# A change to a kernel

A Trainium2 kernel in raw Bass. Each change is traced through the code before it is run; then its result is given, and at the end why.

## The inputs

From the reference program:

~~~python
D_MODEL = 1024
BATCH = 1
SEQ = 512
DEPTH = 2
CHUNK = 64
HEAD_DIM = 64
ATT_HEADS = 6
ATT_WIDTH = ATT_HEADS * HEAD_DIM
ATT_LEFT_CHUNKS = 8
ATT_BAND = (ATT_LEFT_CHUNKS + 1) * CHUNK
REL_CLIP = 128
CONV_WIDTH = D_MODEL // 4
CONV_KERNEL = 31
RET_HEADS = 6
RET_WIDTH = RET_HEADS * HEAD_DIM
D_MIX = ATT_WIDTH + CONV_WIDTH + RET_WIDTH
D_IN = 3 * ATT_WIDTH + 2 * CONV_WIDTH + 4 * RET_WIDTH
SPLITS = (ATT_WIDTH, 2 * ATT_WIDTH, 3 * ATT_WIDTH,
          3 * ATT_WIDTH + 2 * CONV_WIDTH,
          3 * ATT_WIDTH + 2 * CONV_WIDTH + RET_WIDTH,
          3 * ATT_WIDTH + 2 * CONV_WIDTH + 2 * RET_WIDTH,
          3 * ATT_WIDTH + 2 * CONV_WIDTH + 3 * RET_WIDTH)
D_FF = 4 * D_MODEL
ROPE_BASE = 10000.0
EPS = 1e-6
NEG_INF = -1e30
DEPTH_2 = 1
ATTN_PATTERNS = ((128, 1), (512, 4), (2048, 16))
N_PATTERNS = 3
HEADS_PER_PATTERN = 4
N_ATTN_HEADS = N_PATTERNS * HEADS_PER_PATTERN
ATTN_WIDTH = N_ATTN_HEADS * HEAD_DIM
Q_BLOCK = 128
REL_BUCKETS = 32
def setup_inputs(seed=0):
    out = dict(first_inputs(seed))
    for name, value in second_inputs(seed + 1).items():
        if name != "x":
            out[name + "_2"] = value
    return out
def setup_inputs(seed=0):
    import zlib
    import numpy as np
    out = dict(_drawn_inputs(seed))
    spreads = {}
    factors = {'norm_mlp_pre': 3.026,
     'norm_mlp_post': 3.213,
     'conv_ln_g': 3.414,
     'conv_ln_b': 3.704,
     'ffn1_norm_2': 8.0,
     'mix_norm_2': 8.0,
     'ssm_a_re_2': 64.0,
     'ssm_a_im_2': 58.008,
     'ssm_log_dt_2': 64.0,
     'ssm_b_re_2': 64.0,
     'ssm_b_im_2': 64.0,
     'ssm_c_re_2': 64.0,
     'ssm_c_im_2': 64.0,
     'rel_table_2': 2.776,
     'mem_norm_2': 8.0,
     'ffn2_norm_2': 24.754,
     'final_norm_2': 8.006}
    for name, (base, spread) in spreads.items():
        noise = np.random.default_rng([zlib.crc32(name.encode()), seed]).standard_normal(out[name].shape)
        drawn = base * np.exp(spread * noise) if base else spread * noise
        out[name] = __import__('jax').numpy.asarray(drawn.astype(out[name].dtype))
    for name, factor in factors.items():
        out[name] = (out[name] * factor).astype(out[name].dtype)
    return out
~~~

## The kernel

This version passes the check below. Parts that the changes do not touch are left out, as marked.

~~~python
from contextlib import ExitStack
import concourse.bass as bass
import numpy as np
from concourse import mybir
F32 = mybir.dt.float32
F32R = mybir.dt.float32r
I32 = mybir.dt.int32
ALU = mybir.AluOpType
ACT = mybir.ActivationFunctionType
AX_X = mybir.AxisListType.X
P = 128
SEQ = 512
TOKT = SEQ // P
DM = 1024
KD = DM // P
DEPTH = 2
HD = 64
# ... lines 18 to 24 left out
CHUNK = 64
REL_CLIP = 128
D_FF = 4096
EPS = 1e-6
MASKED = -1e30
# ... lines 30 to 55 left out
    def __init__(self, rows, cols, w, kt, kind, src="", group=None, narrow=False):
        self.rows, self.cols, self.w, self.kt, self.kind, self.src = rows, cols, w, kt, kind, src
# ... lines 58 to 77 left out
        b.last = b.group is None or n + 1 == len(pieces) or pieces[n + 1].group != b.group
# ... lines 79 to 82 left out
        b.bank = 0 if b.narrow else 2 * (b.g % 2)
# ... lines 84 to 127 left out
    for half in range(2):
# ... lines 129 to 183 left out
def build(nc, ins, outs):
# ... lines 185 to 189 left out
    with ExitStack() as ctx:
        def at(name, shape, dt, kb):
            return nc.alloc_sbuf_tensor_at(name, shape, dt, offset=BASE + int(kb * 1024))
# ... lines 193 to 198 left out
        x_sb = at("x_sb", [P, KD, SEQ], F32, 48)
        h_hi = at("h_hi", [P, KD, SEQ], F32R, 64)
        h_lo = at("h_lo", [P, KD, SEQ], F32R, 80)
        FZ = 96
        OZ = FZ + 88
        out_sb = at("out_sb", [P, KD, SEQ], F32, OZ)
        CZ = OZ + 16
        fixed = at("fixed", [P, 4 * P], F32, CZ)
        ident, ones, head_ones, swap = [fixed[:, P * i:P * i + P] for i in range(4)]
        rs = at("rs", [P, SEQ], F32, CZ + 2)
# ... lines 209 to 246 left out
        bank = [ctx.enter_context(nc.psum_tensor(f"gemm{i}", [P, SEQ], F32)) for i in range(4)]
        s_ps = [ctx.enter_context(nc.psum_tensor(f"score{i}", [P, SEQ], F32)) for i in range(2)]
        t_ps = ctx.enter_context(nc.psum_tensor("turned", [P, SEQ], F32))
        o_ps = ctx.enter_context(nc.psum_tensor("mixed", [P, SEQ], F32))
# ... lines 251 to 262 left out
        S = {n: sem(n) for n in names}
# ... lines 264 to 266 left out
        def load_block(sp, b, t=ONCE):
# ... lines 268 to 301 left out
        def round_half(act, n, m):
# ... lines 303 to 306 left out
            act.activation(half_of(w_hi, b, m), half_of(w_raw, b, m),
                           ACT.Copy).then_inc(S["w_rounded"] if m else S["half_rounded"], 1)
        def rest_half(dve, n, m, halves):
# ... lines 310 to 312 left out
            else:
                dve.wait_ge(S["half_rounded"], halves)
            dve.tensor_tensor(half_of(w_lo, b, m), half_of(w_raw, b, m), half_of(w_hi, b, m).bitcast(F32),
                              ALU.subtract).then_inc(S["w_rest"] if m else S["half_rest"], 1)
        def product(pe, b, hi, lo, t=ONCE, ready=None, k0=None, width=SEQ, tokens=None, between=None, halfway=None, tile_ready=None, each=None):
# ... lines 318 to 321 left out
            for m in range(b.tiles):
                if b.first and b.need[m]:
                    pe.wait_ge(S["g_free"], t.t(b.need[m]))
                for k in range(b.kt):
# ... lines 326 to 339 left out
                    for j, (lhs, rhs) in enumerate(trio):
                        mm = pe.matmul(dst, lhs, rhs, start=b.first and k == 0 and j == 0,
# ... lines 342 to 344 left out
                    if each and k < b.kt - 1:
                        each(m, k)
                mm.then_inc(S["units"], 1)
                if each:
                    each(m, b.kt - 1)
# ... lines 350 to 353 left out
        def partial(pe, b, hi, lo, ks, ready=None):
# ... lines 355 to 357 left out
            for k in ks:
                if ready is not None:
                    pe.wait_ge(S["h_ready"], ready + k + 1)
                for m in range(b.tiles):
                    if k == 0 and b.need[m]:
                        pe.wait_ge(S["g_free"], b.need[m])
                    c = slice(m * P, (m + 1) * P)
                    dst = bank[b.bank + m][:]
                    pe.matmul(dst, wh[:, k, c], hi[:, k, :], start=k == 0, stop=False)
                    pe.matmul(dst, wh[:, k, c], lo[:, k, :], start=False, stop=False)
                    mm = pe.matmul(dst, wl[:, k, c], hi[:, k, :], start=False, stop=k == b.kt - 1)
                    if k == b.kt - 1:
                        mm.then_inc(S["units"], 1)
        def tile_of(b, m, width=SEQ):
            if b.kind == "feat":
                return bank[b.bank + m][:, 0:width]
            return bank[b.bank + m // 2][:, (m % 2) * 256:(m % 2) * 256 + b.w]
        def norm_squares(act, i, src, sq, wait=None, tiles=range(KD)):
            for k in tiles:
                if wait is not None:
                    act.wait_ge(wait[0], wait[1] + k + 1)
                act.activation(sq[:, k, :], src[:, k, :], ACT.Square).then_inc(S["squares"], 1)
        def norm_add(pe, i, sq, k, n=SEQ):
            pe.wait_ge(S["squares"], KD * (i - 1) + k + 1)
            mm = pe.matmul(o_ps[:, 0:n], ones[:], sq[:, k, :], start=k == 0, stop=k == KD - 1)
            if k == KD - 1:
                mm.then_inc(S["norm_sum"], 1)
        MEM_NORM = 2 + 4 * DEPTH
        def added_by(i):
            return (KD - 2) * (i if i < MEM_NORM else i - 1)
        def squares_added(pool, i, sq, stop=KD - 1):
            base = added_by(i) - (KD - 2)
            for k in range(1, stop):
                pool.wait_ge(S["squares"], KD * (i - 1) + k + 1)
                if k > 1:
                    pool.wait_ge(S["sq_added"], base + k - 1)
                pool.tensor_tensor(sq[:, 0, :], sq[:, 0, :], sq[:, k, :], ALU.add).then_inc(S["sq_added"], 1)
        def added_total(pe, i, sq):
            pe.wait_ge(S["sq_added"], added_by(i))
            pe.matmul(o_ps[:], ones[:], sq[:, 0, :], start=True, stop=False)
            norm_add(pe, i, sq, KD - 1)
        def norm_turn(pe, lay):
            pe.wait_ge(S["rs_ready"], 1 + 4 * lay)
            for q in range(TOKT):
                mm = pe.matmul(o_ps[:, q:q + 1], rs[0:1, P * q:P * q + P], ones[0:1, 0:1], start=True, stop=True)
            mm.then_inc(S["norm_turned"], 1)
        def log_and_exp(act):
            act.preload_act_table_set("natural_log_exp_and_others")
        def norm_rooted(act, i, n=SEQ):
            act.wait_ge(S["norm_sum"], i)
            act.activation(rs[:, 0:n], o_ps[:, 0:n], ACT.Ln, scale=1.0 / DM, bias=eps_c[:, 0:1]).then_inc(S["norm_log"], 1)
            act.wait_ge(S["norm_log"], i)
            act.activation(rs[:, 0:n], rs[:, 0:n], ACT.Exp, scale=-0.5).then_inc(S["rs_ready"], 1)
        def root_in_halves(act, i, p):
            act.wait_ge(S["norm_sum"], i)
            act.activation(rs[:, 0:HALF], o_ps[:, 0:HALF], ACT.Ln, scale=1.0 / DM, bias=eps_c[:, 0:1]).then_inc(S["log_half"], 1)
            act.wait_ge(S["log_half"], p + 1)
            act.activation(rs[:, 0:HALF], rs[:, 0:HALF], ACT.Exp, scale=-0.5).then_inc(S["rs_half"], 1)
            act.activation(rs[:, HALF:SEQ], o_ps[:, HALF:SEQ], ACT.Ln, scale=1.0 / DM, bias=eps_c[:, 0:1]).then_inc(S["norm_log"], 1)
            act.wait_ge(S["norm_log"], i)
            act.activation(rs[:, HALF:SEQ], rs[:, HALF:SEQ], ACT.Exp, scale=-0.5).then_inc(S["rs_ready"], 1)
        def norm_turned(dve, lay):
            dve.wait_ge(S["norm_turned"], lay + 1)
            dve.tensor_scalar(inverse, o_ps[:, 0:TOKT], 1.0, None, ALU.mult).then_inc(S["norm_inv"], 1)
        def norm_scale(dve, i, k, src, dst, gain, n=SEQ):
            if k == 0:
                dve.wait_ge(S["rs_ready"], i)
            dve.scalar_tensor_tensor(out=dst[:, k, :], in0=src[:, k, :], scalar=gain[:, k:k + 1], in1=rs[:, 0:n],
                                     op0=ALU.mult, op1=ALU.mult).then_inc(S["normed"], 1)
        def split_hi(act, j, src, wait_sem, wait_base, hi=h_hi, tiles=range(KD)):
            for k in tiles:
                act.wait_ge(wait_sem, wait_base + k + 1)
                act.activation(hi[:, k, :], src[:, k, :], ACT.Copy).then_inc(S["norm_hi"], 1)
        def pre_norm_dve(dve, i, j, gain, n=SEQ, src=x_sb, tmp=out_sb, hi=h_hi, lo=h_lo, tiles=range(KD + 1)):
# ... lines 432 to 438 left out
        def raw_hi(act, k, gain):
            act.activation(h_hi[:, k, :], x_sb[:, k, :], ACT.Copy, scale=gain[:, k:k + 1]).then_inc(S["norm_hi"], 1)
        def raw_rest(dve, j, k, gain):
            dve.wait_ge(S["norm_hi"], KD * j + k + 1)
            dve.scalar_tensor_tensor(out=h_lo[:, k, :], in0=x_sb[:, k, :], scalar=gain[:, k:k + 1],
                                     in1=h_hi[:, k, :].bitcast(F32), op0=ALU.mult,
                                     op1=ALU.subtract).then_inc(S["h_ready"], 1)
        def add_square(dve, i, k, sq):
            base = added_by(i) - (KD - 2)
            dve.wait_ge(S["squares"], KD * (i - 1) + k + 1)
            if k > 1:
                dve.wait_ge(S["sq_added"], base + k - 1)
            dve.tensor_tensor(sq[:, 0, :], sq[:, 0, :], sq[:, k, :], ALU.add).then_inc(S["sq_added"], 1)
        HALF = SEQ // 2
        def first_tile(dve, i, gain, normed, p):
            for c, root, value, scaled, added in (
                    (slice(0, HALF), S["rs_half"], p + 1, S["scaled_half"], S["x_half"]),
                    (slice(HALF, SEQ), S["rs_ready"], i, S["normed"], S["x_done"])):
# ... lines 457 to 460 left out
                dve.tensor_tensor(x_sb[:, 0, c], x_sb[:, 0, c], out_sb[:, 0, c], ALU.add).then_inc(added, 1)
            dve.wait_ge(S["x_half"], p + 1)
        def post_norm_dve(dve, i, gain, normed, j, next_gain, sq, p, copied=None):
            for k in range(KD):
# ... lines 465 to 472 left out
                dve.tensor_tensor(x_sb[:, k, :], x_sb[:, k, :], out_sb[:, k, :], ALU.add).then_inc(S["x_done"], 1)
# ... lines 474 to 476 left out
        def split_x(act, i, sq, gain, wait, tiles=range(KD)):
            for k in tiles:
                act.wait_ge(wait[0], wait[1] + k + 1)
                raw_hi(act, k, gain)
                act.activation(sq[:, k, :], x_sb[:, k, :], ACT.Square).then_inc(S["squares"], 1)
# ... lines 482 to 485 left out
        def opening(pe, pair, i, sq, ready, order=OPENING, turned=None):
            held = []
            for n, at in enumerate(order):
# ... lines 489 to 493 left out
                else:
# ... lines 495 to 512 left out
                    for b in held:
                        wh = view(w_hi, b)
                        for m in range(b.tiles):
                            mm = pe.matmul(bank[b.bank + m][:], wh[:, k, m * P:(m + 1) * P], h_lo[:, k, :],
# ... lines 517 to 547 left out
        W_OUT = 13
        UP = [17, 33]
# ... lines 550 to 650 left out
        def layer_tensor(pe, lay):
# ... lines 652 to 654 left out
            def layer_norm_mean(j):
                mat, tiles, _ = LN[j]
                for q, m in enumerate(tiles):
                    mm = pe.matmul(t_ps[:], mat[:], out_sb[:, m, :], start=q == 0, stop=q == len(tiles) - 1)
                mm.then_inc(S["ln_mean"], 1)
            def layer_norm_var(j):
                mat, tiles, _ = LN[j]
                pe.wait_ge(S["ln_sq_s"], cnt("ln_sq_s", sum(len(LN[q][1]) for q in range(j + 1))))
                for q, m in enumerate(tiles):
                    mm = pe.matmul(t_ps[:], mat[:], sq_tile(m), start=q == 0, stop=q == len(tiles) - 1)
# ... lines 665 to 677 left out
            def turn(s):
# ... lines 679 to 684 left out
                for j in range(q + 1):
                    mm = pe.transpose(t_ps[:, P * j:P * j + P], probs[:, s % 4, P * j:P * j + P], ident[:])
                mm.then_inc(S["turned_ps"], 1)
            def mix_two(s):
# ... lines 689 to 692 left out
                for j in range(q + 1):
                    for e in range(2):
                        mm = pe.matmul(o_ps[HD * e:HD * e + HD, P * q:P * q + P], value(HD * (h + e), j),
# ... lines 696 to 754 left out
            def pair_var(j):
                pe.wait_ge(S["ln_sq_s"], cnt("ln_sq_s", 2 + j))
                for q in range(TOKT):
                    mm = pe.matmul(t_ps[:, 2 * q:2 * q + 2], sq_tile(4 + j)[:, P * q:P * q + P],
                                   head_ones[:, 0:P:HD], start=True, stop=True)
                mm.then_inc(S["ln_var"], 1)
            def pair_spread(j):
                pe.wait_ge(S["ret_inv"], cnt("ret_inv", j))
                for q in range(TOKT):
                    for head in range(2):
                        one = pair_inverse[:, 2 * q + head:2 * q + head + 1].broadcast_to([P, HD])
                        mm = pe.matmul(t_ps[HD * head:HD * head + HD, P * q:P * q + P], one, ident[:],
# ... lines 767 to 794 left out
            first, second = plan1[W_OUT], plan1[W_OUT + 1]
# ... lines 796 to 814 left out
            for half in range(2):
                first = plan1[UP[half]]
# ... lines 817 to 863 left out
        def layer_scalar(act, lay):
# ... lines 865 to 885 left out
            def layer_norm_root(j):
                act.wait_ge(S["ln_var"], cnt("ln_var", j + 1))
                to, src = (pair_inverse, t_ps[:, 0:2 * TOKT]) if j else (conv_rs, t_ps[:])
# ... lines 889 to 897 left out
            def exponents(i):
                if i < N_ATT:
                    q = att_steps[i][1]
                    act.wait_ge(S["maxed"], cnt("maxed", i + 1))
                    act.activation(probs[:, i % 4, 0:P * (q + 1)], probs[:, i % 4, 0:P * (q + 1)], ACT.Exp,
                                   bias=tiny[:, i % 4:i % 4 + 1],
                                   accum_out=tiny[:, 4 + i % 4:5 + i % 4]).then_inc(S["exped"], 1)
            def softmax(i):
# ... lines 906 to 915 left out
                if i >= 3 and (i - 2) % (2 * TOKT) == 0:
                    pair = (i - 2) // (2 * TOKT)
# ... lines 918 to 955 left out
            for q in range(2):
                act.wait_ge(S["ln_done"], cnt("ln_done", q + 1))
                act.activation(out_sb[:, 3 + q, :], out_sb[:, 3 + q, :], ACT.Silu, scale=ln_g[:, q:q + 1],
                               bias=ln_b[:, q:q + 1]).then_inc(S["act_own"], 1)
# ... lines 960 to 990 left out
                    act.activation(sq_f[:, k, :], tile_of(b, m), ACT.Square).then_inc(S["squares"], 1)
# ... lines 992 to 1010 left out
            first, second = plan1[UP[0]:UP[0] + 2]
# ... lines 1012 to 1045 left out
        def layer_vector(dve, lay, step):
# ... lines 1047 to 1195 left out
            dve.wait_ge(S["rs_ready"], N0 + 2)
            def activated(b, i, t, half):
# ... lines 1198 to 1203 left out
                for m in range(2):
                    at_tile = i * 4 + (2 * j + m)
                    dve.wait_ge(S["f_hi_s"], cnt("f_hi_s", 16 * half + i * 4 + (2 * j + m + 1)))
                    dve.tensor_tensor(f_lo[:, at_tile, :], tt[:, 2 * j + m, :],
                                      f_hi[:, at_tile, :].bitcast(F32), ALU.subtract).then_inc(S["f_ready"], 1)
            first, second = plan1[UP[0]:UP[0] + 2]
# ... lines 1210 to 1225 left out
            for b in plan1[DOWN[1]:DOWN[1] + 8]:
                ending = b.i == DOWN[1] + 7
                if b.last:
                    for m in range(2):
                        k = (b.i - DOWN[1]) // 2 * 2 + m
                        dve.wait_ge(S["units"], b.u0 + m + 1)
                        dve.tensor_tensor(out_sb[:, k, :], out_sb[:, k, :], tile_of(b, m),
# ... lines 1233 to 1247 left out
        v2 = at("v2", [P, TOKT, A2], F32, FZ + 48)
# ... lines 1249 to 1266 left out
        z_sin = at("z_sin", [P, 2, 2, SEQ], F32, 56)
        sp_ = at("state_par", [P, 24, STILES], F32, CZ + 5.5)
        t5a = at("t5a", [P, SLOTS, MEM], F32, FZ + 60)
# ... lines 1270 to 1276 stand in the diff
        low = at("low", [P, SEQ], F32, FZ + 86)
        rden = at("rden", [P, SEQ], F32, FZ + 88)
        ya = at("ya", [P, 2, SEQ], F32, FZ + 90)
# ... lines 1280 to 1288 left out
        keep1 = [rs[:], spare_bc[:]]
        keep2 = [rs[:], spare_x[:, 0, :], spare_x[:, 1, :], spare_end[:]]
        glu_b_t = [rs[:], spare_end[:]]
# ... lines 1292 to 1310 left out
        gains2 = {n: par2[:, 8 * i:8 * i + 8] for i, n in enumerate(("ffn1", "mem", "mix", "ffn2", "final"))}
        a_re, a_im, log_dt = (par2[:, 40 + 16 * i:56 + 16 * i] for i in range(3))
        ssm_d = par2[:, 88:92]
        names2 = ["mem_in", "bc_in", "time_in", "mat_zero", "mats", "turns_a", "turns_s", "fract", "fract_low", "phased",
                  "trig_s", "rotated", "summed", "scanned", "z_sin_s", "z_cos_s", "real_s", "x_kept_s", "x_back", "coef_a",
                  "coef_t", "bbar_s", "turned_b", "bt_s", "values_turned", "values_kept", "bu_ps", "bu_read", "state_s", "y_ps", "y_read", "y_s", "gelu_s",
# ... lines 1317 to 1323 stand in the diff
        n_proj = AT2["gate2"] - first_q
        slot_at = {}
        for s in range(STILES):
            slot_at[divmod((s * 2 * n_proj + STILES // 2) // STILES, 2)] = s
        def slot_of(b, m):
            half, left = divmod(m + 1, b.tiles // 2)
            return slot_at.get((b.i - first_q, half - 1)) if left == 0 else None
        flat_values = rs
# ... lines 1332 to 1356 left out
            h, g, i = steps2[s]
            return (P * (i - 1), 2 * P) if g == 0 and i else (P * i, P)
        def bias_of(s):
            h, g, i = steps2[s]
# ... lines 1361 to 1366 stand in the diff
                    for b in plan2[start:start + body]:
                        load_block(sp, b, Turn(i, dn=body))
            load_loop(0, 11, 2)
            load_loop(AT2["ffn1_down"], 4, 4)
# ... lines 1371 to 1380 left out
            sp.dma_start(x_kept, x_sb[:]).then_inc(S["x_kept_s"], 16)
# ... lines 1382 to 1397 left out
                    sp.wait_ge(S["y_s"], 4)
                    sp.dma_start(t5a[:], A["t5_near"]).then_inc(S["t5_in"], 16)
                    sp.dma_start(t5b[:], A["t5_far"]).then_inc(S["t5_in"], 16)
            for b in plan2[AT2["gate0"] + 3:AT2["ffn2_up"]]:
# ... lines 1402 to 1409 stand in the diff
        MIX_TILES = [range(0, 3), range(3, 5), range(5, KD)]
        def third_tensor(pe):
            cnt = counts(DEPTH)
            N0 = 1 + 4 * DEPTH
            def ffn(name, g_base, i0, sq, ready, order=OPENING):
# ... lines 1415 to 1419 left out
                for i in range(2):
                    for b in plan2[down:down + 8]:
                        product(pe, b, g_hi, g_lo, Turn(i, dn=8, du=16, dt=4),
                                tile_ready=(S["g2_s"], g_base) if i == 0 and b.i < down + 4 else None)
# ... lines 1424 to 1428 left out
            for b in plan2[AT2["mk"]:AT2["u"]]:
                def norm_total(m):
                    if b.i == AT2["mk"] and m == 0:
                        added_total(pe, N0 + 2, x2_sq)
# ... lines 1433 to 1437 left out
            def turn_values(n):
# ... lines 1439 to 1443 left out
                for i in range(TOKT):
                    mm = pe.transpose(t_ps[:, P * i:P * i + P], flat_values[:, P * i:P * i + P], ident[:])
                mm.then_inc(S["values_turned"], 1)
                values[0] = n + 1
            def turn_b(s):
# ... lines 1449 to 1454 left out
                for j in range(2):
                    mm = pe.transpose(t_ps[:, P * j:P * j + P], b_mat[:, s % 4, j, :], ident[:])
                mm.then_inc(S["turned_b"], 1)
            def scan_in(s):
# ... lines 1459 to 1461 left out
                for j in range(2):
                    mm = pe.matmul(s_ps[j][:], b_turned[:, s % 2, P * j:P * j + P], u_sb[:, s // 4, :],
                                   start=True, stop=True)
                mm.then_inc(S["bu_ps"], 1)
            def scan_out(s):
# ... lines 1467 to 1470 left out
                for j in range(2):
                    mm = pe.matmul(o_ps[:], c_mat[:, s % 4, j, :], state[:, s % 2, j, :],
                                   start=s % 4 == 0 and j == 0, stop=s % 4 == 3 and j == 1)
                mm.then_inc(S["y_ps"], 1)
# ... lines 1475 to 1493 left out
            def score_free(n):
# ... lines 1495 to 1498 left out
                elif n >= 2:
                    pe.wait_ge(S["s2_exp"], n - 1)
# ... lines 1501 to 1505 left out
            def scores2(s):
                h, g, i = steps2[s]
                t, r = 2 * g + h // 2, slice(HD * (h % 2), HD * (h % 2) + HD)
# ... lines 1509 to 1513 left out
            def turn2(n):
# ... lines 1515 to 1517 left out
                else:
                    pe.wait_ge(S["s2_exp"], n + 1)
                if n:
                    pe.wait_ge(S["s2_turn"], n)
                else:
                    pe.wait_ge(S["bt_s"], STILES)
                for j in range(size // P):
                    mm = pe.transpose(t_ps[:, P * j:P * j + P], row2[:, n % 3, P * j:P * j + P], ident[:])
                mm.then_inc(S["s2_turn_ps"], 1)
            def mix_x(n):
                h, i = xsteps[n]
                pe.wait_ge(S["s2_turn"], n + 1)
# ... lines 1530 to 1536 left out
                for j in range(MEMT):
                    mm = pe.matmul(mix2_bank[h % 2][:, P * i:P * i + P], mv[:, j, P * h:P * h + P],
                                   row2_t[:, n % 2, P * j:P * j + P], start=j == 0, stop=j == MEMT - 1)
                mm.then_inc(S["s2_mix"], 1)
            def mix_two(s):
                h, g, i = steps2[s]
# ... lines 1543 to 1549 stand in the diff
                    else:
# ... lines 1551 to 1569 stand in the diff
                        if n < NX:
                            scores_x(n + e)
                        elif n < N_ALL:
                            scores2(n + e - NX)
# ... lines 1574 to 1594 left out
                else:
                    if j == 0:
                        pe.wait_ge(S["rest2"], 10)
                    product(pe, b, ya_hi, ya_lo)
            for b in plan2[AT2["w_out2"]:AT2["ffn2_up"]]:
                product(pe, b, mg_hi, mg_lo, tile_ready=(S["mg_s"], 0) if b.i == AT2["w_out2"] else None)
            ffn("ffn2", F2T, N0 + 3, mix_sq, cnt("h_ready", 3 * KD), FIRST_OPENING)
            added_total(pe, N0 + 4, out_sb)
        def third_gpsimd(pool):
            cnt = counts(DEPTH)
            N0 = 1 + 4 * DEPTH
            def silu_by_root(base):
                with pool.Fori(0, 11) as i:
                    for m in range(2):
                        pool.wait_ge(S["silu"], base + i * 2 + (m + 1))
                        pool.tensor_tensor(swi[:, m, :], swi[:, m, :], rs[:], ALU.mult).then_inc(S["silu_r"], 1)
# ... lines 1611 to 1619 left out
            def mats(s):
# ... lines 1621 to 1624 left out
                for q in range(2):
                    r = slice(SSM_N * q, SSM_N * q + SSM_N)
                    c = slice(32 * b + 16 * q, 32 * b + 16 * q + 16)
                    f = slice(SSM_G * s, SSM_G * s + SSM_G)
# ... lines 1629 to 1631 left out
            def whole_turns(s):
                if s >= 2:
                    pool.wait_ge(S["fract"], s - 1)
                to = phase[:, s % 2, :]
                pool.tensor_scalar(to, time_t[:], sp_[:, 9, s:s + 1], MAGIC, ALU.mult,
                                   ALU.add).then_inc(S["turns_a"], 1)
                pool.wait_ge(S["turns_a"], s + 1)
                pool.tensor_scalar(to, to, MAGIC, None, ALU.subtract).then_inc(S["turns_s"], 1)
# ... lines 1640 to 1669 left out
            for a in range(HEAD_PAIRS):
                first, over, _ = sums_of(a, 0)
                if a:
                    pool.wait_ge(S["s2_mix"], N_ALL)
# ... lines 1674 to 1681 left out
                for g in range(PATTERNS):
                    to, den, m = sums_of(a, g)
                    pool.wait_ge(S["weigh"], PATTERNS * a + g + 1)
                    step(pool.tensor_tensor(den, den, m, ALU.mult))
                    step(pool.tensor_tensor(to, to, m, ALU.mult))
                    if g:
                        step(pool.tensor_tensor(over, over, den, ALU.add))
                        step(pool.tensor_tensor(first, first, to, ALU.add))
# ... lines 1690 to 1692 left out
            for q in range(4):
                pool.wait_ge(spill[q], spill_base[q] + 32)
            pool.dma_start(x_sb[:], x_kept).then_inc(S["x_back"], 16)
# ... lines 1696 to 1701 stand in the diff
            J0 = 3 * DEPTH
            def evacuate(b, dst, func=ACT.Copy, scale=1.0, width=SEQ, m0=0):
                for m in range(b.tiles):
                    act.wait_ge(S["units"], b.u0 + (m + 1 if b.kind == "feat" else m // 2 * 2 + 2))
                    act.activation(dst(m), tile_of(b, m, width), func, scale=scale).then_inc(S["g_free"], 1)
            def ffn(name, i0):
# ... lines 1708 to 1713 left out
                def round_gated(b, i, t):
                    for m in range(2):
                        act.wait_ge(S["g_free"], t.t(b.t0 + m + 1))
                        act.activation(g_hi[:, i * 2 + m, :], swi[:, 2 + m, :], ACT.Copy).then_inc(S["g2_hi"], 1)
                first, second = plan2[up:up + 2]
                open_act(act, i0, first)
                gate(first, 0, ONCE)
                round_gated(second, 0, ONCE)
                round_block(act, second.n + 2)
                with act.Fori(1, 11) as i:
                    t = Turn(i, dn=2, du=4, dt=4)
                    gate(first, i, t)
                    round_block(act, first.n + 2, t)
# ... lines 1727 to 1729 left out
                def down_pair(i):
                    for q in range(2):
                        for b in plan2[down + 4 * q:down + 4 * q + 4]:
# ... lines 1733 to 1735 left out
                            if name == "ffn2" and b.i == down + 4 * q + 1 and k >= 0:
                                norm_squares(act, N0 + 4, x_sb, out_sb, wait=(S["g_free"], summed), tiles=(k, k + 1))
                            if name == "ffn1" and b.i == down + 4 * q + 1 and k >= 0:
                                act.wait_ge(S["h_ready"], cnt("h_ready", 2 * KD))
                                norm_squares(act, N0 + 2, x_sb, x2_sq, wait=(S["g_free"], summed), tiles=(k, k + 1))
# ... lines 1741 to 1750 left out
            norm_squares(act, N0 + 2, x_sb, x2_sq, wait=(S["g_free"], plan2[AT2["ffn1_down"]].t0), tiles=(KD - 2, KD - 1))
# ... lines 1752 to 1768 left out
            act.activation(sp_[:, 7, :], sp_[:, 5, :], ACT.Sin, scale=-1.0,
                           bias=quarter[:, 0:1]).then_inc(S["coef_a"], 1)
# ... lines 1771 to 1782 left out
            def copy_b(s):
# ... lines 1784 to 1786 left out
                act.activation(b_turned[:, s % 2, :], t_ps[:, 0:2 * P], ACT.Copy).then_inc(S["bt_s"], 1)
# ... lines 1788 to 1790 left out
            for b in plan2[AT2["q"]:AT2["gate2"]]:
                for m in range(b.tiles):
# ... lines 1793 to 1796 left out
                    if n is not None:
                        c = 256 + P * n
                        act.wait_ge(S["values_turned"], n + 1)
                        act.activation(v2[:, :, c:c + P], t_ps[:].rearrange("p (i f) -> p i f", i=TOKT),
                                       ACT.Copy).then_inc(S["values_kept"], 1)
                    act.wait_ge(S["units"], b.u0 + (m + 1 if b.kind == "feat" else m // 2 * 2 + 2))
                    src = tile_of(b, m)
                    if b.i < AT2["v"]:
                        to, t = (q2, 2 * (b.i - AT2["q"]) + m) if b.i < AT2["k"] else (k2, 2 * (b.i - AT2["k"]) + m)
# ... lines 1806 to 1822 left out
                    act.activation(dst, src, ACT.Copy).then_inc(S["g_free"], 1)
# ... lines 1824 to 1832 left out
            def copy_turned(n):
                size = MEM if n < NX else keys_of(n - NX)[1]
                act.wait_ge(S["s2_turn_ps"], n + 1)
                if n >= 2:
                    act.wait_ge(S["s2_mix"], n - 1)
                act.activation(row2_t[:, n % 2, 0:size], t_ps[:, 0:size], ACT.Copy).then_inc(S["s2_turn"], 1)
            def copy_mixed(group):
                a, g = divmod(group, PATTERNS)
                act.wait_ge(S["s2_mix"], NX + GROUP * (group + 1))
# ... lines 1842 to 1844 left out
                for dst, src in zip(sums_of(a, g), (mix2_bank[0], mix2_bank[1], bank[3])):
# ... lines 1846 to 1848 left out
                    act.activation(d, s_, ACT.Copy).then_inc(S["s2_out"], 1)
# ... lines 1850 to 1854 left out
            def exponent2(n):
                act.wait_ge(S["s2_max"], n + 1)
                if n < NX:
                    act.activation(row2[:, n % 3, :], s_ps[n % 2][:, 0:MEM], ACT.Exp, scale=P ** -0.5,
                                   bias=peak[:, N2 + n:N2 + n + 1],
                                   accum_out=peak[:, 64 + n % 2:65 + n % 2]).then_inc(S["s2_exp"], 1)
                else:
# ... lines 1862 to 1868 stand in the diff
                if n == N_ALL:
                    act.wait_ge(S["s2_ps"], N_ALL)
                    for q in range(4):
                        act.wait_ge(spill[q], spill_base[q] + 32)
                    for j, t in enumerate((1, 3, 5)):
# ... lines 1874 to 1879 left out
                if left == 0 and 1 <= group <= XH:
                    h = group - 1
                    act.wait_ge(S["s2_mix"], TOKT * (h + 1))
                    act.activation(yx[:, h, :], mix2_bank[h % 2][:], ACT.Copy).then_inc(S["yx_s"], 1)
# ... lines 1884 to 1888 left out
                if YS_AT <= n < YS_AT + 4:
                    act.wait_ge(S["s2_mix"], NX)
                    act.activation(ys_hi[:, n - YS_AT, :], u_sb[:, n - YS_AT, :],
                                   ACT.Copy).then_inc(S["ys_hi_s"], 1)
            for b in plan2[AT2["gate2"]:AT2["branch"]]:
                for m in range(2):
# ... lines 1895 to 1910 left out
                    act.activation(dst, tile_of(b, m), ACT.Copy).then_inc(S["g_free"], 1)
# ... lines 1912 to 1923 left out
            def merged_hi(tiles):
                for t in tiles:
                    act.wait_ge(S["merged"], t + 1)
                    act.activation(mg_hi[t], total[t], ACT.Copy).then_inc(S["mg_hi_s"], 1)
            for (kind, j), b in branches:
                if (kind, j) == ("b", 0):
                    act.wait_ge(S["s2_mix"], N_ALL)
                    act.wait_ge(S["yx_s"], XH)
                    for k in range(4):
                        act.activation(yx_hi[:, k, :], yx[:, k, :], ACT.Copy).then_inc(S["y_hi_s"], 1)
                if kind == "b":
                    act.wait_ge(S["g_free"], b.t0)
                    for m in range(2):
# ... lines 1937 to 1939 left out
                        act.activation(glu_b_t[m], tile_of(b, m), ACT.Sigmoid if j else ACT.Copy).then_inc(S["g_free"], 1)
# ... lines 1941 to 1953 left out
                if (kind, j) == ("a", 1):
                    act.wait_ge(S["ya_s"], HEAD_PAIRS)
                    for k in range(2):
                        act.activation(ya_hi[:, k, :], ya[:, k, :], ACT.Copy).then_inc(S["y_hi_s"], 1)
# ... lines 1958 to 1967 left out
            merged_hi(range(6, KD))
            for b in plan2[AT2["w_out2"]:AT2["ffn2_up"]]:
                k = 2 * (b.i - AT2["w_out2"])
# ... lines 1971 to 1978 stand in the diff
            cnt = counts(DEPTH)
            def ffn(name, g_base, i0):
                up, down = AT2[name + "_up"], AT2[name + "_down"]
                def by_root(b, i, t):
                    dve.wait_ge(S["g_free"], t.t(b.t0))
                    for m in range(2):
                        dve.wait_ge(S["units"], t.u(b.u0 + m + 1))
                        dve.tensor_tensor(swi[:, m, :], tile_of(b, m), rs[:], ALU.mult).then_inc(S["g_free"], 1)
                def gated(b, i, t):
# ... lines 1988 to 1991 left out
                    for m in range(2):
                        dve.wait_ge(S["g2_hi"], g_base + i * 2 + (m + 1))
                        dve.tensor_tensor(g_lo[:, i * 2 + m, :], swi[:, 2 + m, :], g_hi[:, i * 2 + m, :].bitcast(F32),
                                          ALU.subtract).then_inc(S["g2_s"], 1)
                def mem_scaled():
                    pre_norm_dve(dve, N0 + 1, J0 + 1, gains2["mem"], MEM, mem_sb, mem_t, m_hi, m_lo)
                first, second = plan2[up:up + 2]
                rest_block(dve, first.n + 2)
                dve.wait_ge(S["rs_ready"], i0)
                by_root(first, 0, ONCE)
                gated(second, 0, ONCE)
                rest_block(dve, second.n + 2)
                with dve.Fori(1, 11) as i:
                    t = Turn(i, dn=2, du=4, dt=4)
                    by_root(first, i, t)
                    rest_block(dve, first.n + 2, t)
                    gated(second, i, t)
                    rest_block(dve, second.n + 2, t)
                def down_pair(i):
                    for q in range(2):
                        for b in plan2[down + 4 * q:down + 4 * q + 4]:
                            t = Turn(i, dn=8, du=16, dt=4)
                            if b.last:
# ... lines 2015 to 2083 left out
            def phase_step(s, part):
                if s == STILES:
                    return
                to = trig[:, s % 2, 1, :]
# ... lines 2088 to 2172 left out
            def combined(a):
                first, over, _ = sums_of(a, 0)
# ... lines 2175 to 2294 left out
            for b in plan2[AT2["w_out2"]:AT2["ffn2_up"]]:
                for m in range(2):
                    k = 2 * (b.i - AT2["w_out2"]) + m
                    dve.wait_ge(S["units"], b.u0 + m + 1)
                    dve.tensor_tensor(x_sb[:, k, :], x_sb[:, k, :], tile_of(b, m), ALU.add).then_inc(S["g_free"], 1)
# ... lines 2300 to 2309 stand in the diff
                begin_sync(sp)
                for lay in range(DEPTH):
                    layer_sync(sp, lay)
                third_sync(sp)
            @block.tensor
            def _(pe):
                begin_tensor(pe)
                for lay in range(DEPTH):
# ... lines 2318 to 2320 left out
            def _(pool):
                for lay in range(DEPTH):
# ... lines 2323 to 2325 left out
            def _(act):
                begin_scalar(act)
                for lay in range(DEPTH):
# ... lines 2329 to 2331 left out
            def _(dve):
# ... lines 2333 to 2338 left out
                for lay in range(DEPTH):
                    layer_vector(dve, lay, step)
                third_vector(dve, step)
def packed(plan, *mats):
    mats = dict(mats)
    out = np.zeros((len(plan), P, WSIZE), np.float32)
    for n, b in enumerate(plan):
        a = mats[b.src][b.rows:b.rows + b.kt * P, b.cols:b.cols + b.w]
# ... lines 2347 to 2363 left out
def constants():
    half = HD // 2
# ... lines 2366 to 2389 left out
def laid_out(a):
# ... lines 2391 to 2403 left out
    bias = a["attn_rel_bias"][:, :, np.clip(SEQ - P + p - c, -REL_CLIP, REL_CLIP) + REL_CLIP]
    bias = np.where((p < CHUNK) & (c >= SEQ - CHUNK), np.float32(MASKED), bias)
# ... lines 2406 to 2436 left out
~~~

## The check

Each version is built for the chip and then run in the instruction-level simulator with its race detector on. The run must end, and the outputs must be finite and agree with the reference within bounds. A version can fail by a data race, a semaphore race, a deadlock, NaN or inf, wrong values, a read of memory that it has not written, or a refusal by the build. The simulator fills memory that was never written with NaN and refuses most reads of bytes that still belong to an earlier tile. The race detector takes semaphore waits and drains, with what follows from them, as order. Queue order serves between TensorE's matmuls and transposes, except in the row-tile case below; on another engine it does not order a compute instruction's write after an earlier compute instruction's read, whatever the distance. It also counts as data races, when nothing orders them, two engines on one PSUM bank and 32-partition quadrant, reads included; two matmuls from different row tiles of one tiling mode into one bank and quadrant; and two Pool instructions in which different Q7 cores both read or both write the same 16 partitions, the cores being counted from each operand's start partition. A wait on an engine's compute instruction covers its earlier compute instructions. Most reads of SBUF or PSUM bytes last written under another tensor's name are refused, padding included.

## Change 1, to the kernel above

~~~diff
--- before.py
+++ after.py
@@ -1270,7 +1270,7 @@
         t5b = at("t5b", [P, 2, SLOTS, P], F32, FZ + 64)
         row2 = at("row2", [P, 3, MEM], F32, FZ + 68)
         row2_t = at("row2_t", [P, 2, MEM], F32, FZ + 71)
-        peak = at("peak", [P, 80], F32, FZ + 73)
+        peak = at("peak", [P, 80 + 48], F32, FZ + 73)
         mix2_bank = [o_ps, bank[2]]
         pv = at("pv", [P, 2, PATTERNS, SEQ], F32, 48)
         mb = at("mb", [P, 2 * PATTERNS, SEQ], F32, FZ + 74)
@@ -1317,7 +1317,7 @@
                   "t5_in", "s2_ps", "s2_bias", "s2_max", "s2_exp", "s2_prob", "s2_turn_ps", "s2_turn", "s2_mix", "s2_out",
                   "low_s", "weigh", "lowest", "pool_own", "pv_sum", "ya_s", "yx_s", "ys_hi_s", "y_hi_s", "rest2", "merged", "mg_hi_s", "mg_s",
                   "spill0", "spill1", "spill2", "spill3", "gates_in", "gate_n_in", "sig", "glu_mul",
-                  "g2_hi", "g2_s", "final_s", "stored"]
+                  "g2_hi", "g2_s", "gained", "final_s", "final_p", "stored"]
         S.update({n: sem(n) for n in names2})
         n_up, n_down = F2T, F2T - 2
         first_q = AT2["q"]
@@ -1361,6 +1361,8 @@
             if g == 0:
                 return t5a[:, h, :] if i else t5a[:, h, P:2 * P]
             return t5b[:, g - 1, h, :]
+        FINAL_PAIRS = (0, 4, 2, 6)
+        POOL_PAIR = 4
         def third_sync(sp):
             def load_loop(start, turns, body):
                 with sp.Fori(0, turns) as i:
@@ -1402,8 +1404,11 @@
                 load_block(sp, b)
             load_loop(AT2["ffn2_up"], 11, 2)
             load_loop(AT2["ffn2_down"], 4, 4)
-            for k in range(0, KD, 2):
-                sp.wait_ge(S["final_s"], k + 2)
+            for n, k in enumerate(FINAL_PAIRS):
+                if k == POOL_PAIR:
+                    sp.wait_ge(S["final_p"], 2)
+                else:
+                    sp.wait_ge(S["final_s"], (6, 8)[n // 2] if n else 4)
                 sp.dma_start(outs[0].rearrange("(k p) t -> p k t", p=P)[:, k:k + 2],
                              out_sb[:, k:k + 2, :]).then_inc(S["stored"], 16)
             sp.wait_ge(S["stored"], KD // 2 * 16)
@@ -1543,7 +1548,6 @@
                 n = NX + s
                 k0, size = keys_of(s)
                 group = s // GROUP
-                pe.wait_ge(S["s2_turn"], n + 2)
                 if i == 0:
                     if group:
                         pe.wait_ge(S["s2_out"], 3 * group)
@@ -1551,19 +1555,21 @@
                         pe.wait_ge(S["yx_s"], XH)
                 c = slice(P * i, P * i + P)
                 halves = [slice(HD * e, HD * e + HD) for e in range(2)]
+                pe.wait_ge(S["s2_exp"], n + 2)
+                for to, first in ((bank[3], s), (mix2_bank[1], 80 + s)):
+                    for e in range(2):
+                        pe.matmul(to[halves[e], c], peak[:, first + e:first + e + 1].broadcast_to([P, HD]), ident[:],
+                                  start=True, stop=True)
+                pe.wait_ge(S["s2_turn"], n + 2)
                 for j in range(size // P):
                     last = j == size // P - 1
                     kt = k0 // P + j
                     for e in range(2):
                         f = 2 * P * g + HD * (h + e)
-                        pe.matmul(mix2_bank[0][halves[e], c], v2[:, kt, f:f + HD], row2_t[:, (n + e) % 2, P * j:P * j + P],
-                                  start=j == 0, stop=last)
-                    for e in range(2):
-                        pe.matmul(mix2_bank[1][halves[e], c], ones[:, 0:HD], row2_t[:, (n + e) % 2, P * j:P * j + P],
-                                  start=j == 0, stop=last)
-                for e in range(2):
-                    pe.matmul(bank[3][halves[e], c], peak[:, s + e:s + e + 1].broadcast_to([P, HD]), ident[:],
-                              start=True, stop=True).then_inc(S["s2_mix"], 1)
+                        mm = pe.matmul(mix2_bank[0][halves[e], c], v2[:, kt, f:f + HD],
+                                       row2_t[:, (n + e) % 2, P * j:P * j + P], start=j == 0, stop=last)
+                        if last:
+                            mm.then_inc(S["s2_mix"], 1)
             def attend2(n):
                 if n % 2 == 0:
                     for e in range(2):
@@ -1696,6 +1702,10 @@
             squares_added(pool, N0 + 3, mix_sq)
             silu_by_root(F2T)
             squares_added(pool, N0 + 4, out_sb)
+            pool.wait_ge(S["gained"], 2)
+            pool.wait_ge(S["rs_ready"], N0 + 4)
+            for k in (POOL_PAIR, POOL_PAIR + 1):
+                pool.tensor_tensor(out_sb[:, k, :], x_sb[:, k, :], rs[:], ALU.mult).then_inc(S["final_p"], 1)
         def third_scalar(act):
             cnt = counts(DEPTH)
             N0 = 1 + 4 * DEPTH
@@ -1862,7 +1872,8 @@
                     s = n - NX
                     size = keys_of(s)[1]
                     act.activation(row2[:, n % 3, 0:size], row2[:, n % 3, 0:size], ACT.Exp,
-                                   bias=peak[:, s:s + 1]).then_inc(S["s2_exp"], 1)
+                                   bias=peak[:, s:s + 1],
+                                   accum_out=peak[:, 80 + s:81 + s]).then_inc(S["s2_exp"], 1)
             def softmax2(n):
                 if 2 <= n <= N_ALL + 1:
                     copy_turned(n - 2)
@@ -1971,8 +1982,11 @@
                 split_x(act, N0 + 3, mix_sq, gains2["ffn2"], (S["g_free"], plan2[AT2["w_out2"]].t0), tiles=(k, k + 1))
                 round_block(act, b.n + 2)
             ffn("ffn2", N0 + 3)
+            act.wait_ge(S["squares"], KD * (N0 + 3) + KD - 2)
+            for k in (POOL_PAIR, POOL_PAIR + 1):
+                act.activation(x_sb[:, k, :], x_sb[:, k, :], ACT.Copy, scale=gains2["final"][:, k:k + 1]).then_inc(S["gained"], 1)
             norm_squares(act, N0 + 4, x_sb, out_sb, wait=(S["g_free"], plan2[AT2["ffn2_down"]].t0), tiles=(KD - 2, KD - 1))
-            norm_rooted(act, N0 + 4)
+            root_in_halves(act, N0 + 4, 2 * DEPTH)
         def third_vector(dve, step):
             N0 = 1 + 4 * DEPTH
             J0 = 3 * DEPTH
@@ -2300,10 +2314,18 @@
                     raw_rest(dve, J0 + 3, k, gains2["ffn2"])
                 rest_block(dve, b.n + 2)
             ffn("ffn2", F2T, N0 + 3)
+            def final(k, c):
+                dve.scalar_tensor_tensor(out=out_sb[:, k, c], in0=x_sb[:, k, c], scalar=gains2["final"][:, k:k + 1],
+                                         in1=rs[:, c], op0=ALU.mult, op1=ALU.mult).then_inc(S["final_s"], 1)
+            dve.wait_ge(S["rs_half"], 2 * DEPTH + 1)
+            for k in (0, 1):
+                final(k, slice(0, HALF))
             dve.wait_ge(S["rs_ready"], N0 + 4)
-            for k in range(KD):
-                dve.scalar_tensor_tensor(out=out_sb[:, k, :], in0=x_sb[:, k, :], scalar=gains2["final"][:, k:k + 1],
-                                         in1=rs[:], op0=ALU.mult, op1=ALU.mult).then_inc(S["final_s"], 1)
+            for k in (0, 1):
+                final(k, slice(HALF, SEQ))
+            for pair in FINAL_PAIRS[2:]:
+                for k in (pair, pair + 1):
+                    final(k, slice(0, SEQ))
         with nc.Block() as block:
             @block.sync
             def _(sp):
~~~

### Trace

**Step 1. Hunks in order.**
- `peak` grows from 80 to 128 fp32 columns at FZ+73.
- Semaphores `gained` and `final_p` are added.
- `FINAL_PAIRS` and `POOL_PAIR` are added.
- The output DMAs go by pair (0, 4, 2, 6), waiting on `final_s` or `final_p`.
- `mix_two` moves its `s2_turn` wait down, adds an `s2_exp` wait, replaces the `ones` product into `mix2_bank[1]` by a broadcast of `peak[:, 80 + s]`, and moves the `s2_mix` increments.
- Pool forms output tiles 4 and 5.
- `exponent2` gains `accum_out`.
- ACT scales `x_sb` tiles 4 and 5 in place and takes the last root in halves.
- DVE forms the other output tiles.

**Step 2. Does the larger `peak` reach a neighbour?** 128 × 4 = 512 bytes from FZ+73 end at FZ+73.5. `mb` starts at FZ+74. Tensors in omitted lines could lie at FZ+73.3, but none printed does.

**Step 3. Do columns 80.. collide inside `peak`?** The constants give 12 heads × 4 query blocks, so N2 is taken as 48. With 4 memory heads and TOKT = 4, NX is 16. Then `s` uses 0..47, `N2 + n` uses 48..63, `64 + n % 2` uses 64 and 65, and `80 + s` uses 80..127. All are disjoint and in bounds, and each new column is written once.

**Step 4. Is the new denominator the same number?** The old one summed `row2_t` over keys with `ones`. The new one is the accumulator of the `Exp` that writes `row2[:, n % 3, 0:size]`, the same values that `turn2` transposes. The Trainium skill's ScalarE table page says that the accumulator output adds the fp32 results along the free dim. The matmul yields the sum over p of peak[p] · ident[p, q] = peak[q] on all 64 rows of a half, which is the old layout. `copy_mixed` still takes o_ps, bank[2], bank[3] as value, denominator, maximum, and the pair loop writes `(bank[3], s), (mix2_bank[1], 80 + s)`. The roles match.

**Step 5. Are the `peak` columns ready when PE reads them?** `pe.wait_ge(S["s2_exp"], n + 2)`: at s=0, n=16, it asks for 18 increments, one per step, so steps 0..17 have completed, with columns 80 and 81. At the last pair, s=46, n=62, it asks for 64 = N_ALL. The maxima `peak[:, s]` were written before, since `exponent2` waits `s2_max` at n+1. Each read is ordered.

**Step 6. Do the earlier PSUM writes overtake a reader?** bank[3] and bank[2] are now written before the `s2_turn` wait. At the first block of a later group, `pe.wait_ge(S["s2_out"], 3 * group)` still precedes, and it covers all three copies of the preceding group. For group 0 the `yx_s` wait at XH remains above and frees bank[2]. bank[3] was last evacuated in the projection loop by ACT `g_free` copies, which stand earlier on ACT than the attention exponents, so `s2_exp` ≥ 18 covers them. Blocks i=1..3 of a group have no reader until `copy_mixed`.

**Step 7. Do the accumulation flags survive?** The two new products per bank each have `start=True, stop=True` and nothing accumulates on them. A clear of written bits leaves the data of earlier columns. In o_ps the two e-chains are in partitions 0-63 and 64-127, so in different quadrants, and one start does not clear the other's bits. All contractions are 128 rows deep, so no second row tile arises.

**Step 8. Does the moved `s2_mix` count still mean the same?** For a pair the increments come from the last j of e=0 and then e=1: two per call, as before. At n=16 the count goes 16 → 17 → 18. `copy_turned(18)` overwrites `row2_t` slot 0 after waiting for 17, which the last e=0 product gives; that product is the last reader of slot 0. `copy_turned(19)` waits for 18, after the last reader of slot 1. `copy_mixed` asks for NX + GROUP·(group+1), by which time the earlier bank[2] and bank[3] products are complete, as the skill's TensorE page has matmuls complete in program order. No cycle is added: `s2_turn` n+2 already depended on that exponent.

**Step 9. Is scaling tiles 4 and 5 in place safe?** With N0 = 9, the wait is 8·12 + 6 = 102, so the squares of tiles 0..5 are complete; those squares waited on the `g_free` of the residual adds. The two scalings therefore follow both DVE's writes and ACT's own reads. The tail squares touch tiles 6 and 7 only. The omitted lines that set k in `down_pair` must give squares 0..5; the tail call for `(KD - 2, KD - 1)` and the total of eight agree. Afterwards only Pool reads tiles 4 and 5: DVE's list is pairs 0, 2, 6.

**Step 10. Root in halves: do the counts fit?** p = 4 asks `log_half` for 5. Two post-norms per layer over DEPTH = 2 would give p = 0..3 before; the calls are in omitted lines, but `post_norm_dve` takes `p` and i runs by four per layer. `norm_log` and `rs_ready` each rise once, as in `norm_rooted`. Each Exp waits for its Ln. The full `rs_ready` covers the first half too, as an earlier ACT instruction. Older readers of rs finish as before, ahead of `norm_sum`.

**Step 11. Does any output write hit squares still being read?** Pool's own adds read out_sb tiles 4 and 5, and its queue does not order the later write. The chain does: `rs_ready` 13 follows `norm_sum`, which follows PE's wait for `sq_added` = 6·12 = 72, the last add. DVE's first half-writes of tile 0 wait on `rs_half` 5, behind the same `norm_sum`, so PE's reads of tiles 0 and 7 are over. DVE reads rs columns 0..255 while ACT writes 256..511, which do not overlap. Pool reads SBUF only, fp32, which is legal for it.

**Step 12. Do the output DMAs wait enough?** n=0, pair 0: `final_s` ≥ 4, two tiles by two halves. n=1, pair 4: `final_p` ≥ 2. For n=2, `n // 2` is 1, so the wait is 8 rather than 6: late but safe. For n=3 it is 8, the total 4 + 4. Four transfers give 64 = KD // 2 · 16. Tile arithmetic is x·gain·rs in each branch.

**Step 13. Weighing.** No fault was found in the printed lines. What remains open is the unseen p numbering and the unseen neighbours of `peak`. The riskiest new access is Pool's write over the squares, closed by `pe.wait_ge(S["sq_added"], added_by(i))` behind `rs_ready`. The forecast is that the version passes.

Verdict before the run: it passes the check (chance of passing: 88 in 100).

### Result

The version passed the check. It also gave the right result on a Trainium2 chip.

## Why change 1 passed

A near version failed with a data race:

~~~text
PsumBankConflict: PSUM bank conflict (core 0): Activation READ(mixed) and the earlier PE WRITE(mixed) both use PSUM bank 7, partitions 0-31, and nothing orders them: the earlier instruction is PE instruction #11082 and engine Activation is only synchronized with PE instructions through #11080.
Prior Instruction I-10529 :  PE Matmult wait:S[squares]>=104 out=[dt.float32@mixed_set+256:[[512, 128], [1, 256]]] in=[dt.float32@out_sb_55_set+3840:[[4096, 128], [1, 256]], dt.float32@fixed_56_set+128:[[512, 128], [1, 128]]] start_tensor_calc=False stop_tensor_calc=True tile_size=(128, 128) tile_position=(0, 0)  update:S[norm_sum]++1
[cut]
~~~

From that version to this one (the hunks that bear on the fault; 2 others are left out):

~~~diff
--- before.py
+++ after.py
@@ -411,13 +410,8 @@
             act.activation(rs[:, 0:n], rs[:, 0:n], ACT.Exp, scale=-0.5).then_inc(S["rs_ready"], 1)
         def root_in_halves(act, i, p):
-            if i == LAST_NORM:
-                act.wait_ge(S["sum_half"], 1)
-            else:
-                act.wait_ge(S["norm_sum"], i)
+            act.wait_ge(S["norm_sum"], i)
             act.activation(rs[:, 0:HALF], o_ps[:, 0:HALF], ACT.Ln, scale=1.0 / DM, bias=eps_c[:, 0:1]).then_inc(S["log_half"], 1)
             act.wait_ge(S["log_half"], p + 1)
             act.activation(rs[:, 0:HALF], rs[:, 0:HALF], ACT.Exp, scale=-0.5).then_inc(S["rs_half"], 1)
-            if i == LAST_NORM:
-                act.wait_ge(S["norm_sum"], i)
             act.activation(rs[:, HALF:SEQ], o_ps[:, HALF:SEQ], ACT.Ln, scale=1.0 / DM, bias=eps_c[:, 0:1]).then_inc(S["norm_log"], 1)
             act.wait_ge(S["norm_log"], i)
@@ -1612,9 +1606,5 @@
                 product(pe, b, mg_hi, mg_lo, tile_ready=(S["mg_s"], 0) if b.i == AT2["w_out2"] else None)
             ffn("ffn2", F2T, N0 + 3, mix_sq, cnt("h_ready", 3 * KD), FIRST_OPENING)
-            pe.wait_ge(S["sq_added"], added_by(N0 + 4))
-            for half, signal in ((slice(0, HALF), "sum_half"), (slice(HALF, SEQ), "norm_sum")):
-                pe.matmul(o_ps[:, half], ones[:], out_sb[:, 0, half], start=True, stop=False)
-                pe.wait_ge(S["squares"], KD * (N0 + 4))
-                pe.matmul(o_ps[:, half], ones[:], out_sb[:, KD - 1, half], start=False, stop=True).then_inc(S[signal], 1)
+            added_total(pe, N0 + 4, out_sb)
         def third_gpsimd(pool):
             cnt = counts(DEPTH)
~~~

The most breakable place is the last norm's switch from `norm_rooted(act, N0 + 4)` to `root_in_halves`. Its first Ln reads only `o_ps[:, 0:HALF]`, which invites starting once that half is summed. The printed line that keeps it right is `act.wait_ge(S["norm_sum"], i)`, with i = 13, placed before both Ln. `norm_sum` is raised by the closing matmul at k = `KD - 1`, which covers all 512 columns, so PE has finished with the bank.

The near version waited there on `sum_half` instead, while PE went on with the second half, columns 256..511 of the same bank. The message names PE #11082, the closing matmul of that half (`mixed_set+256`, `norm_sum`), as a write, and an Activation read of `mixed` on bank 7, partitions 0-31, synchronized only through #11080. The read is likely the first-half Ln; #11080 is likely the matmul that raised `sum_half`.

The rule comes from the check's statement and the message, and the Trainium skill's PSUM page agrees: two engines conflict on one bank and quadrant even at disjoint columns. The page adds that the hardware raises an error and that readers mostly get wrong data. The near version on a chip: not run.

The trace in hindsight. The forecast was right. Step 11 comes closest to deciding it: it places both roots behind `norm_sum`. But step 10 checks only semaphore counts and the order on `rs`, and step 11 only `out_sb` and `rs`; neither asks whether PE could still write the bank of `o_ps` while the first Ln reads it, the risk shown by the near version. Recounted and correct: 8·12 + 6 = 102, `added_by(13)` = 6·12 = 72, and the `s2_mix` waits of 17 and 18. Step 2 (neighbours of `peak`), step 3 (N2 = 48, NX = 16), step 6 (bank[3] evacuation), step 9 (k in `down_pair`) and step 10 (earlier p values) rested partly on left-out lines; the simulator pass shows no fault from them there.

To carry over. When a read of a PSUM result is split into column halves, check that the first half's wait covers the other engine's last write to the whole bank and quadrant, not just to the columns read.
